# A change to a kernel

A Trainium2 kernel in Tile. Each change is traced through the code before it is run; then its result is given, and at the end why.

## The inputs

From the reference program:

~~~python
D_MODEL = 1024
BATCH = 1
SEQ = 256
DEPTH = 2
GRID_W = 64
CTX_LEN = 256
D_CONV = 512
CONV_K = 31
D_SSD = 512
SSD_HEADDIM = 64
SSD_HEADS = D_SSD // SSD_HEADDIM
SSD_GROUPS = 2
SSD_STATE = 128
SSD_CONV_K = 5
SSD_CHUNK = 128
D_BC = SSD_GROUPS * SSD_STATE
D_XBC = D_SSD + 2 * D_BC
D_MIX = D_CONV + D_SSD
D_IN = 2 * D_CONV + D_SSD + D_XBC + 2 * SSD_HEADS
MOE_GROUPS = 4
MOE_PER_GROUP = 4
N_EXPERTS = MOE_GROUPS * MOE_PER_GROUP
MOE_TOPK = 2
EXPERT_FF = 256
RMS_EPS = 1e-6
LN_EPS = 1e-5
DEPTH_2 = 4
CHUNK = 64
N_MIXERS = 3
EPS = 1e-6
N_FOX = (DEPTH_2 + 2) // 3
N_S5 = (DEPTH_2 + 1) // 3
N_POOL = DEPTH_2 // 3
FOX_HEADS = 16
FOX_HEAD_DIM = D_MODEL // FOX_HEADS
Q_BLOCK = 128
FOX_IN = 3 * D_MODEL + FOX_HEADS
FORGET_BIAS_CENTER = 3.0
S5_GROUP = 16
S5_GROUPS = D_MODEL // S5_GROUP
S5_STATE = 64
S5_DT_MIN = 1e-3
S5_DT_MAX = 1e-1
POOL_WINDOWS = (2, 4, 8, 16)
POOL_GROUPS = len(POOL_WINDOWS)
POOL_WIDTH = D_MODEL // POOL_GROUPS
F32 = jnp.float32
def setup_inputs(seed=0):
    out = dict(first_inputs(seed))
    for name, value in second_inputs(seed + 1).items():
        if name != "x":
            out[name + "_2"] = value
    return out
def setup_inputs(seed=0):
    import zlib
    import numpy as np
    out = dict(_drawn_inputs(seed))
    spreads = {}
    factors = {'g_mix': 3.019,
     'conv_ln_g': 5.606,
     'conv_ln_b': 5.427,
     'ssd_conv_b': 7.797,
     'd_skip': 64.0,
     'ssd_norm_g': 8.363,
     'b_router_group': 39.857,
     'b_router_expert': 27.828,
     's5_a_re_2': 64.0,
     's5_b_re_2': 2.92,
     's5_b_im_2': 2.849,
     's5_c_re_2': 2.9,
     's5_c_im_2': 2.858,
     'pool_b_2': 8.0,
     'g_ffn': 4.906,
     'conv_b': 2.727}
    for name, (base, spread) in spreads.items():
        noise = np.random.default_rng([zlib.crc32(name.encode()), seed]).standard_normal(out[name].shape)
        drawn = base * np.exp(spread * noise) if base else spread * noise
        out[name] = jnp.asarray(drawn.astype(out[name].dtype))
    for name, factor in factors.items():
        out[name] = (out[name] * factor).astype(out[name].dtype)
    return out
~~~

## The kernel

This version passes the check below. Parts that the changes do not touch are left out, as marked.

~~~python
from contextlib import ExitStack
import concourse.bass as bass
import concourse.tile as tile
from concourse import mybir
from concourse._compat import with_exitstack
F32 = mybir.dt.float32
F32R = mybir.dt.float32r
I32 = mybir.dt.int32
BF16 = mybir.dt.bfloat16
AF = mybir.ActivationFunctionType
ALU = mybir.AluOpType
AX = mybir.AxisListType
PSUM = bass.MemoryType.PSUM
P = 128
D = 1024
KC = D // P
T = 256
EPS = 1e-6
LN_EPS = 1e-5
N_EXP = 16
class Net:
    def __init__(self, ctx, tc, inp, out):
        self.ctx, self.tc, self.nc, self.i, self.out = ctx, tc, tc.nc, inp, out
        self.cp = ctx.enter_context(tc.tile_pool(name="consts", bufs=1))
        self.x = self.cp.tile([P, KC, T], F32, name="x")
        self.dp = ctx.enter_context(tc.tile_pool(name="scratch", bufs=1, space=bass.MemoryType.DRAM))
        self.wpool(ctx, 5, 3)
    def mm(self, out, a, b, start, stop):
        self.nc.tensor.matmul(out, a, b, start=start, stop=stop, skip_group_check=True)
    def mm3(self, out, wh, wl, xh, xl, start, stop):
        self.mm(out, wh, xh, start, False)
        self.mm(out, wh, xl, False, False)
        self.mm(out, wl, xh, False, stop)
    def split(self, hi, lo, src, lo_eng=None):
        self.nc.scalar.activation(hi, src, AF.Copy)
        (lo_eng or self.nc.vector).tensor_tensor(lo, src, hi.bitcast(F32), op=ALU.subtract)
    def wpool(self, c, raw, w):
        self.wp = c.enter_context(self.tc.tile_pool(name="weights", bufs=1))
# ... lines 39 to 49 left out
    def consts(self):
# ... lines 51 to 55 left out
        self.ident = cp.tile([P, P], F32, name="ident")
        mask(self.ident, ALU.is_equal)
        self.ones = cp.tile([P, P], F32, name="ones")
        nc.vector.memset(self.ones, 1.0)
# ... lines 60 to 73 left out
        nc.vector.tensor_copy(self.identb, self.ident)
# ... lines 75 to 86 left out
        nc.vector.tensor_copy(self.pick[0:16], self.ident[0:16, 0:16])
        nc.vector.tensor_copy(self.pick[32:48], self.ident[32:48, 32:48])
        self.rsn = self.cp.tile([P, 2 * T], F32, name="rs1")
    def columns(self, name, parts, q):
# ... lines 91 to 93 left out
        at = 0
        for ap, r in parts:
            q.dma_start(t[at:at + r], ap)
            at += r
        ps = self.pm.tile([P, n], F32, name="colps", tag="mm")
        nc.tensor.transpose(ps, t, self.ident[:n, :n])
# ... lines 100 to 102 left out
    def rstd(self, r, ps, n, eps=0):
        self.nc.scalar.activation(r, ps, AF.Sqrt, bias=self.eps[:, eps:eps + 1], scale=1.0 / n)
        self.nc.vector.reciprocal(r, r)
    def block1(self):
        nc, tc, i = self.nc, self.tc, self.i
        with ExitStack() as c1:
# ... lines 109 to 121 left out
            for l in range(2):
                with ExitStack() as c2:
                    self.tmp = c2.enter_context(tc.tile_pool(name="tmp", bufs=1))
                    self.pm = c2.enter_context(tc.tile_pool(name="pm", bufs=8, space=PSUM))
                    self.mmtag, self.t2b = "mm", 5
# ... lines 127 to 136 left out
    def load_x(self):
# ... lines 138 to 141 left out
        ps = self.pm.tile([P, 16], F32, name="c16p", tag="mm")
        nc.tensor.transpose(ps, c16, self.ident[:16, :16])
# ... lines 144 to 151 left out
        self.fill(3)
        xr = []
        for s, name in enumerate(("x", "ctx")):
            xr.append(self.b16("xr", F32, [P, 2, D]))
            nc.sync.dma_start(xr[s], i[name].rearrange("a (j p) d -> p (a j) d", p=P))
        self.params(0, nc.scalar)
        self.fill(3)
        self.ssq_begin(2)
        for k in range(KC):
            ps = self.pm.tile([P, 4, P], F32, name="xps", tag="mm")
            for s in range(2):
                for j in range(2):
                    nc.tensor.transpose(ps[:, 2 * s + j], xr[s][:, j, k * P:(k + 1) * P], self.ident)
# ... lines 165 to 194 left out
    def ada(self, l):
# ... lines 196 to 205 left out
        def turn(b, a0, a1):
# ... lines 207 to 216 left out
            if b != 1 and a0 == 0:
                n, at, gn = (0, 8, "g_mix") if b == 0 else (1, 32, "g_ffn")
# ... lines 219 to 246 left out
    def fill(self, n, hold=False):
        for m in range(n):
            self.hold = hold and m == n - 1
            for g in self.adag:
                if next(g, self) is not self:
                    self.units += 1
                    break
    def vec(self, l, v, k, s):
        return self.AD[l][:, 8 * v + k, s:s + 1]
    def ssq_begin(self, streams):
        self.ssq, self.ssn = self.pm.tile([P, streams * T], F32, name="ssq", tag="mm"), streams
    def ssq_add(self, k):
        n = self.ssn * T
        sq = self.tmp.tile([P, n], F32, name="sq", tag="t2", bufs=self.t2b)
# ... lines 261 to 265 left out
        self.nc.scalar.activation(r, self.ssq, AF.Sqrt, bias=self.eps[:, 0:1], scale=1.0 / D)
        self.nc.vector.reciprocal(r, r)
    def modulated(self, l, which, streams, out_f=None, each=None, xs=None):
# ... lines 269 to 271 left out
        xh, xl = xs or (self.b16("xh"), self.b16("xl"))
        for k in range(KC):
            t = self.tmp.tile([P, n], F32, name="nrm", tag="t2", bufs=self.t2b)
            f = self.tmp.tile([P, n], F32, name="nrmf", tag="t2", bufs=self.t2b) if out_f is None else out_f[:, k, :n]
            for s in range(streams):
                sl = slice(s * T, s * T + T)
                (nc.gpsimd if s and not which else nc.vector).tensor_tensor(t[:, sl], self.hs[s][:, k], r[:, sl], op=ALU.mult)
                nc.scalar.activation(f[:, sl], t[:, sl], AF.Identity, bias=self.vec(l, 3 * which, k, s),
                                     scale=self.A[l][:, which, k, s:s + 1])
# ... lines 281 to 284 left out
    def b16(self, name, dt=F32R, shape=None):
        return self.big.tile(shape or [P, KC, 2 * T], dt, name=name, tag="b16", bufs=5)
    def mixer(self, l):
        nc, i = self.nc, self.i
        last = l == 1
        NS = 1 if last else 2
        NX = T * NS
# ... lines 292 to 304 left out
        xh, xl = self.modulated(l, 0, 2, each=first)
# ... lines 306 to 363 left out
        ssq = self.pm.tile([P, NX], F32, name="ssq", tag="mm")
# ... lines 365 to 373 left out
        ws, ps = {}, {}
# ... lines 375 to 411 left out
        t = lambda n: (pool or self.tmp).tile([x.shape[0]] + shape, F32, name=n, tag=n if pool else "t2", bufs=1 if pool else self.t2b)
        e, u, g, m = t("sp_e"), t("sp_u"), t("sp_g"), t("sp_m")
        nc.scalar.activation(e, x, AF.Abs)
        nc.scalar.activation(e, e, AF.Exp, scale=-1.0)
# ... lines 416 to 484 left out
    def conv_norm(self, l, cz, NX):
        nc, pv = self.nc, self.PV[l]
        t = lambda n: self.tmp.tile([P, NX], F32, name=n, tag="t2", bufs=self.t2b)
        pm = self.pm.tile([P, NX], F32, name="mu", tag="mm")
# ... lines 489 to 491 left out
        nc.scalar.activation(mu, pm, AF.Copy, scale=1.0 / 512)
# ... lines 493 to 495 left out
        ps = self.pm.tile([P, NX], F32, name="ssq", tag="mm")
        for c in range(4):
            sq = t("sq")
# ... lines 499 to 504 left out
        self.rstd(r, ps, 512, eps=1)
# ... lines 506 to 511 left out
    def decays(self, dta, NS):
        nc, tmp, pm = self.nc, self.tmp, self.pm
# ... lines 514 to 538 left out
        for q in range(2):
            nc.scalar.activation(cols[:, q], pc[:, q], AF.Copy, scale=1.0 if q else -1.0)
        return rows, erow, cols
    def scaled(self, j, xbc, xdt, dt):
# ... lines 543 to 545 left out
        for c in range(4):
            nc.tensor.transpose(pt[:, c * P:c * P + P], xbc[:, c, j * P:j * P + P], self.ident)
        for d in range(2):
            nc.vector.tensor_tensor(hd(xdt[:, 2 * j + d]), hd(pt), dt[:, j, 8 * d:8 * d + 8, None].to_broadcast([P, 8, 64]), op=ALU.mult)
    def ssd(self, l, xbc, xdt, cz, dt, dta, rows, NS, ssq, conv, cnorm):
        nc, pv, tmp, pm = self.nc, self.PV[l], self.tmp, self.pm
# ... lines 552 to 554 left out
        st = self.b16("st", F32)
# ... lines 556 to 558 left out
        es = self.b16("es", F32, [P, 4, 6, P])
        def states():
            pw = pm.tile([P, 2, 16], F32, name="pw", tag="mm")
            self.mm(pw[:, 0, 0:8], self.GT, dta[:, 2, 0:8], True, False)
            self.mm(pw[:, 0, 0:8], self.ones, dta[:, 3, 0:8], False, False)
# ... lines 564 to 566 left out
            self.mm(pw[:, 1, 8:16], self.ones, dta[:, 2, 8:16], False, True)
# ... lines 568 to 571 left out
            for j in (2, 3):
                pt = pm.tile([P, 512], F32, name="ptx", tag="mm")
                js = slice(j * P, j * P + P)
                for c in range(4):
                    nc.tensor.transpose(pt[:, c * P:c * P + P], xbc[:, c, js], self.ident)
                for d in range(2):
                    nc.vector.tensor_tensor(hd(xw[:, j - 2, d]), hd(pt), wst[:, j - 2, 8 * d:8 * d + 8, None].to_broadcast([P, 8, 64]), op=ALU.mult)
                pb = pm.tile([P, 2, P], F32, name="ptb", tag="mm")
                for g in range(2):
                    nc.tensor.transpose(pb[:, g], xbc[:, 4 + g, js], self.ident)
                nc.scalar.activation(bt[:, j - 2], pb, AF.Copy)
                yield
            for d in range(2):
                ph = pm.tile([P, 512], F32, name="ph", tag="mm")
                for g in range(2):
                    gs = slice(g * T, g * T + T)
                    for j in range(2):
                        self.mm(ph[:, gs], bt[:, j, g], xw[:, j, d, gs], j == 0 and g == 0, j == 1)
                nc.scalar.activation(h0[:, d], ph, AF.Copy)
                yield
        def finish(s, c):
# ... lines 593 to 595 left out
            sq = tmp.tile([P, T], F32, name="sq", tag="t2", bufs=self.t2b)
            nc.scalar.activation(sq, y, AF.Square)
            return lambda: self.mm(ssq[:, sl], self.ones, sq, c == 0 and s == NS - 1, c == 3)
        def carry(c):
            y, cT = xbc[:, c, 0:T], xbc[:, 6 + c // 2, 0:T]
            pz = pm.tile([P, 2, T], F32, name="pz", tag="mm")
            eA = tmp.tile([P, 2, T], F32, name="eA", tag="t2", bufs=self.t2b)
            for e in range(2):
                pA = pm.tile([P, 2, T], F32, name="pA", tag="mm")
                for d in range(2):
                    h = 8 * d + 2 * c + e
                    self.mm(pA[:, d], self.pick[:, h:h + 1].to_broadcast([P, P]), erow[:, d], d == 0, d == 1)
                hs = slice(64 * e, 64 * e + 64)
                nc.scalar.activation(eA[hs], pA[hs], AF.Copy)
# ... lines 610 to 615 left out
        def head(n, s, c, e):
# ... lines 617 to 623 left out
            for d in range(2):
                self.mm(L[:, 2 * d:2 * d + 2], self.pick[:, 8 * d + h:8 * d + h + 1].to_broadcast([P, P]), RT[s][:, :, d], d == 0, False)
# ... lines 626 to 637 left out
                pys[s, c] = pm.tile([P, T], F32, name="py", tag="mm")
# ... lines 639 to 651 left out
        live, n, before = [], 0, states()
# ... lines 653 to 655 left out
        while todo or live or later:
            if todo:
                live.insert(0, head(n, *todo.pop(0)))
            live = [g for g in live if next(g, self) is not self]
            while sums:
                sums.pop(0)()
            if next(before, self) is self and later:
                s, c = later.pop(0)
                if s == 0:
                    carry(c)
                sums.append(finish(s, c))
            if n < half:
                conv(8)
            elif n == half:
# ... lines 670 to 677 stand in the diff
        for f in sums:
            f()
        for _ in cnorm:
            pass
    def moe_dram(self, c, NT):
        dr = self.dr = c.enter_context(self.tc.tile_pool(name="edram", bufs=1, space=bass.MemoryType.DRAM))
        self.yd = dr.tile([2 * NT, D], F32, name="yd")
        self.ods = dr.tile([NT, N_EXP], I32, name="od"), dr.tile([NT, N_EXP], F32, name="wd")
        return dr
    def zero_rows(self):
# ... lines 688 to 690 left out
        for a in range(8):
            self.nc.gpsimd.dma_start(y[a], z[:, None, :].to_broadcast([P, D // T, T]))
# ... lines 693 to 696 left out
    def moe0(self, cap):
        nc, tc = self.nc, self.tc
        NS, NT, TC = 2, 2 * T, 4
        with ExitStack() as c2:
            self.t2b = 3
            tmp = self.tmp = c2.enter_context(tc.tile_pool(name="etmp", bufs=1))
            td = self.dr.tile([NT, D], F32, name="td")
            pe = self.pm = c2.enter_context(tc.tile_pool(name="pe", bufs=1, space=PSUM))
            self.mmtag = "py"
            ws = self.moe_weights(0)
            f = self.b16("mf", F32)
            tt = self.b16("tt", F32).rearrange("p k (j d) -> p (k j d)", j=1).rearrange("p (j d) -> p j d", j=TC)
            def rows(k, pt):
                (nc.vector.tensor_copy if k % 2 else nc.scalar.copy)(tt[:, :, k * P:k * P + P], pt)
            self.fill(2)
            logits = self.routed(0, NS, f, rows, tmp, pe, 1, (self.b16("xh"), self.b16("xl")))
            xh, xl = self.mod
            for j in range(TC):
                nc.scalar.dma_start(td[j * P:j * P + P], tt[:, j])
            self.fill(6, True)
            r = self.route(TC, logits, tmp, pe)
            slots = self.slots(cap, TC, r, tmp, pe)
            xy = self.b16("xy", F32, [P, 4, D])
            nc.gpsimd.memset(xy[:, 0:2], 0.0)
            next(slots)
            gt = self.b16("gt", F32R, [P, 2, 2, KC, P])
            def gather(e):
                nc.gpsimd.indirect_dma_start(
                    out=xy[:cap, e % 2], out_offset=None, in_=td,
                    in_offset=bass.IndirectOffsetOnAxis(ap=self.slot[e // 4][0][:cap, e % 4:e % 4 + 1], axis=0),
                    bounds_check=NT - 1, oob_is_err=False)
            hl = {}
            def weighted(e):
                wcol = self.slot[3][2][:cap, e % 4:e % 4 + 1]
                def put(py):
                    py = py.rearrange("p a b -> p (a b)")
                    if e % 2 == 0:
                        hl[e // 2] = self.b16("yhl", F32R, [P, 2, 2, D])
                    y = hl[e // 2][:, e % 2]
                    nc.scalar.activation(y[:cap, 0], py[:cap], AF.Copy, scale=wcol)
                    nc.vector.scalar_tensor_tensor(y[:cap, 1], py[:cap], wcol, y[:cap, 0].bitcast(F32), op0=ALU.mult, op1=ALU.subtract)
                return put
            def residual(m, s, ps):
                o = self.hs[s][:, m]
                nc.vector.scalar_tensor_tensor(o, ps, self.vec(0, 5, m, s), o, op0=ALU.mult, op1=ALU.add)
            def written(s):
                y = self.yd.rearrange("(j p k) d -> j p k d", p=P, k=2)
                for j in range(2):
                    nc.sync.dma_start(yt[:, j], y[2 * s + j])
                    for b in range(2):
                        bs = slice(512 * b, 512 * b + 512)
                        nc.gpsimd.tensor_tensor(yt[:, j, 0, bs], yt[:, j, 0, bs], yt[:, j, 1, bs], op=ALU.add)
                yield
                for m in range(KC):
                    px = pe.tile([P, T], F32, name="px", tag="px", bufs=2)
                    for j in range(2):
                        nc.tensor.transpose(px[:, j * P:j * P + P], yt[:, j, 0, m * P:m * P + P], self.ident)
                    residual(m, s, px)
            def added(e0):
                for m in range(KC):
                    px = pe.tile([P, 2 * T], F32, name="px", tag="px", bufs=2)
                    for n in range(4):
                        e, q = e0 + n // 2, n % 2
                        self.mm(px, hl[e // 2][:cap, e % 2, q, m * P:m * P + P], self.oht[e % 4][:cap], n == 0, n == 3)
                    for s in range(NS):
                        residual(m, s, px[:, s * T:s * T + T])
                    yield m
            pend, back = None, None
            for e in range(N_EXP + 1):
# ... lines 766 to 772 stand in the diff
                    _, sidx, wcol, _, _ = self.slot[e // 4]
                    q = slice(e % 4, e % 4 + 1)
# ... lines 775 to 793 stand in the diff
                    next(back, None)
            self.ssq, self.ssn = pe.tile([P, NT], F32, name="ssq", tag="gu", bufs=2), NS
            prev = None
            for m in added(14):
                sq = tmp.tile([P, NT], F32, name="sq", tag="t2", bufs=self.t2b)
                for s in range(NS):
                    nc.scalar.activation(sq[:, s * T:s * T + T], self.hs[s][:, m], AF.Square)
                if m % 2:
# ... lines 802 to 807 stand in the diff
        it = tmp.tile([P, NT], I32, name="iti", tag="t2", bufs=self.t2b)
        nc.gpsimd.iota(it, pattern=[[1, NT]], base=0, channel_multiplier=0)
        itf = tmp.tile([P, NT], F32, name="itf", tag="t2", bufs=self.t2b)
        nc.gpsimd.tensor_copy(itf, it)
        self.oht = [tmp.tile([P, NT], F32R, name=f"oht{q}") for q in range(4)]
        for q in range(4):
            nc.gpsimd.tensor_scalar(self.oht[q][:cap], itf[:cap], self.slot[3][4][:, q:q + 1], None, op0=ALU.is_equal)
    def expert_step(self, cur, pend):
        for g in (cur, pend, cur, pend):
            if g is not None:
                next(g, None)
        return cur
    def overflowed(self, over, TC, NT, xh, xl, ws, tmp, pe, y, raw):
        nc, tc = self.nc, self.tc
        od, wd = self.ods
        with tc.If(over > 0):
            with tc.For_i(0, N_EXP, 1) as e:
                oc = tmp.tile([P, TC], I32, name="oc")
                wc = tmp.tile([P, TC], F32, name="wc")
                for dst, src in ((oc, od), (wc, wd)):
                    nc.sync.dma_start(dst, src[:, bass.ds(e, 1)].rearrange("(j p) a -> p (j a)", p=P), allow_slow_non_contiguous=True)
                one = [a[bass.ds(e, 1)].rearrange("a p k f -> p (a k) f") for a in ws]
                for j in range(TC):
                    js = slice(j * P, j * P + P)
                    for _ in self.expert(xh[:, :, js], xl[:, :, js], P, one, tmp, pe,
                                         self.scattered(y(j), P, wc[:, j:j + 1], oc[:, j:j + 1], NT), raw):
                        pass
    def moe1(self, cap):
        nc, tc = self.nc, self.tc
        NT, TC, G = T, 2, 4
        with ExitStack() as c2, ExitStack() as c3:
            self.t2b = 3
            tmp = self.tmp = c2.enter_context(tc.tile_pool(name="etmp", bufs=1))
            self.moe_dram(c2, NT)
            pa = c2.enter_context(tc.tile_pool(name="pe", bufs=1, space=PSUM))
            pb = c3.enter_context(tc.tile_pool(name="pg", bufs=1, space=PSUM))
            class Banks:
                @staticmethod
                def tile(shape, dt, name, tag=None, bufs=1):
                    tag = tag or name
                    if tag == "ph":
                        tag, bufs = "gu", 2
                    return (pa if tag in ("gu", "py") else pb).tile(shape, dt, name=name, tag=tag, bufs=bufs)
            pe = self.pm = Banks
            self.mmtag = "py"
            ws = self.moe_weights(1)
            y0 = tmp.tile([P, D], F32, name="y", tag="y", bufs=2)
# ... lines 855 to 857 left out
            xh, xl, th, tl = (self.b8(n) for n in ("xh", "xl", "th", "tl"))
            th, tl = (a.rearrange("p k t -> p (k t)").rearrange("p (j d) -> p j d", j=TC) for a in (th, tl))
            f = tmp.tile([P, 2, KC, G * cap], F32, name="mf", tag="gt", bufs=2)
            f = f.rearrange("p a k n -> p (a k n)")[:, :KC * T].rearrange("p (k t) -> p k t", k=KC)
            gts = [tmp.tile([P, 2, KC, G * cap], F32R, name="gt", tag="gt", bufs=2)]
# ... lines 863 to 865 left out
            logits = self.routed(1, 1, f, rows, tmp, pe, 1, (xh, xl))
# ... lines 867 to 869 left out
            oh = []
            def onehot():
                next(slots)
                oh.append(tmp.tile([P, TC, G * cap], F32R, name="ohr", tag="ohr", bufs=2))
                nc.scalar.activation(oh[-1], self.slot[-1][3].rearrange("p j g n -> p j (g n)"), AF.Copy)
            def gather(g, k):
                ks = slice(k * P, k * P + P)
                px = pe.tile([P, G * cap], F32, name="px", bufs=2)
                for j in range(TC):
                    self.mm(px, th[:, j, ks], oh[g][:, j], j == 0, False)
                    self.mm(px, tl[:, j, ks], oh[g][:, j], False, j == TC - 1)
                self.split(gts[g][:, 0, k], gts[g][:, 1, k], px)
            def turned(e):
                o = tmp.tile([P, T], F32R, name=f"oht{e % 4}")
                pt = pe.tile([P, T], F32, name="pot", tag="px", bufs=2)
                es = slice(e % 4 * cap, e % 4 * cap + cap)
                for j in range(TC):
                    nc.tensor.transpose(pt[:cap, j * P:j * P + P], oh[3][:, j, es].bitcast(F32), self.ident)
                nc.scalar.activation(o[:cap], pt[:cap], AF.Copy)
                return o
            onehot()
            over = self.overflow(cap, TC, r, tmp, pe)
# ... lines 892 to 894 left out
            def added(e):
                wcol = self.slot[3][2][:cap, e % 4:e % 4 + 1]
                def put(py):
                    py = py.rearrange("p a b -> p (a b)")
                    y = self.b8("yhl").rearrange("p k t -> p (k t)").rearrange("p (a d) -> p a d", a=2)
                    nc.scalar.activation(y[:cap, 0], py[:cap], AF.Copy, scale=wcol)
# ... lines 901 to 910 left out
            pend = None
            for e in range(N_EXP + 1):
                if e < N_EXP:
                    g, n = divmod(e, G)
                    if n == 0 and g < 3:
                        onehot()
                        gts.append(tmp.tile([P, 2, KC, G * cap], F32R, name="gt", tag="gt", bufs=2))
                    if e < 12:
                        _, sidx, wcol, _, _ = self.slot[g]
                        q = slice(n, n + 1)
                        put = self.scattered(tmp.tile([P, D], F32, name="y", tag="y", bufs=2), cap, wcol[:, q], sidx[:, q], NT)
# ... lines 922 to 924 left out
                    cur = self.expert(gts[g][:, 0, :, es], gts[g][:, 1, :, es], cap, [w[e] for w in ws], tmp, pe, put)
# ... lines 926 to 930 left out
                pend = self.expert_step(cur if e < N_EXP else None, pend)
# ... lines 932 to 937 left out
                if e == 2:
                    self.overflowed(over, TC, NT, xh, xl, ws, tmp, pe, lambda j: tmp.tile([P, D], F32, name="y", tag="y", bufs=2), tmp.tile([P, 2 * D], F32, name="raw0"))
                if e == 13:
                    y = self.yd.rearrange("(j p k) d -> j p k d", p=P, k=2)
                    yt = []
# ... lines 943 to 952 left out
    def tail(self, acc, part, tmp, pe):
        nc, V = self.nc, self.V
        self.prep_begin(V["gg"])
        ssq = pe.tile([P, 2, T], F32, name="ssq", tag="gu", bufs=2)
        prev = None
        for m in range(KC):
# ... lines 959 to 964 left out
            t2 = lambda n: tmp.tile([P, T], F32, name=n, tag="t2", bufs=self.t2b)
# ... lines 966 to 972 left out
        nc.scalar.activation(r, self.rs1, AF.Copy, scale=EPS)
# ... lines 974 to 984 left out
    def gathered(self, t, o, cap, pe):
        nc = self.nc
        gh, gl = o[:, 0], o[:, 1]
        for b in range(2):
            px = pe.tile([P, 4, P], F32, name="px", bufs=2)
# ... lines 990 to 995 left out
    def expert(self, xh, xl, n, ws, tmp, pe, put, rare=None):
# ... lines 997 to 1003 left out
        gu = pe.tile([P, 2, 256], F32, name="gu", bufs=2)
# ... lines 1005 to 1017 left out
        nc.vector.tensor_tensor(hid[:n], hid[:n], gu[:n, 1], op=ALU.mult)
        yield
        ph = pe.tile([P, 2, P], F32, name="ph", bufs=1)
        for f in range(2):
            nc.tensor.transpose(ph[:, f, :n], hid[:n, f * P:f * P + P], self.ident[:n, :n])
# ... lines 1023 to 1026 left out
        rd = raw(ws[2], 2, D)
        py = pe.tile([P, 2, 512], F32, name="py", bufs=1)
        for f in range(2):
            wh, wl = self.piece(rd[:, f], [D])
# ... lines 1031 to 1036 left out
    def first_max(self, v, n, tmp, shape):
# ... lines 1038 to 1041 left out
        b = lambda t: t[:, :, None].to_broadcast([P] + shape)
        nc.vector.tensor_reduce(m, v, axis=AX.X, op=ALU.max)
        nc.vector.tensor_tensor(o, v, b(m), op=ALU.is_equal)
        nc.vector.tensor_tensor(o, o, self.desc[:, None, :].to_broadcast([P] + shape), op=ALU.mult)
# ... lines 1046 to 1048 left out
    def router_weights(self, l):
# ... lines 1050 to 1052 left out
        for n, at in (("group", slice(0, 4)), ("expert", slice(4, 20))):
            nc.sync.dma_start(wr[:, :, at], i[f"w_router_{n}"][l].rearrange("(k p) n -> p k n", p=P))
            nc.sync.dma_start(br[:, at], i[f"b_router_{n}"][l].rearrange("(a n) -> a n", a=1).broadcast_to([P, at.stop - at.start]))
# ... lines 1056 to 1058 left out
    def routed(self, l, NS, f, rows, tmp, pr, nf, xs):
        nc = self.nc
        TC, NT = 2 * NS, NS * T
# ... lines 1062 to 1066 left out
        pl = pr.tile([40, TC * P], F32, name="tmw", tag="gu", bufs=2)
        def each(k, xh, xl):
            pt = pr.tile([P, TC, P], F32, name="xt", tag="px", bufs=2)
            for j in range(TC):
                nc.tensor.transpose(pt[:, j], f[:, k, j * P:j * P + P], self.ident)
            rows(k, pt)
            self.mm(pl, wrs[:, k], xh[:, k, :NT], k == 0, False)
            self.mm(pl, wrs[:, k], xl[:, k, :NT], False, k == KC - 1)
            self.fill(nf)
# ... lines 1076 to 1078 left out
        nc.vector.tensor_tensor(lg, pl[:, :, 0:20], br[:, None, :].to_broadcast([P, TC, 20]), op=ALU.add)
        nc.vector.tensor_tensor(lg, lg, pl[:, :, 20:40], op=ALU.add)
        return lg
    def route(self, TC, lg, tmp, pr):
# ... lines 1083 to 1086 left out
        b4 = lambda t: t[:, :, None].to_broadcast([P, TC, 4])
# ... lines 1088 to 1099 left out
        o44 = og[:, :, :, None].to_broadcast([P, TC, 4, 4])
# ... lines 1101 to 1111 left out
        ws = t1("ws")
        nc.vector.tensor_tensor(ws, m1, m2, op=ALU.add)
        nc.vector.reciprocal(ws, ws)
        nc.vector.tensor_tensor(ws, ws, gp, op=ALU.mult)
        nc.vector.tensor_tensor(m1, m1, ws, op=ALU.mult)
        nc.vector.tensor_tensor(m2, m2, ws, op=ALU.mult)
# ... lines 1118 to 1123 left out
        for dst, src in ((sel, s4), (kk, o2), (comb, w4)):
            nc.vector.tensor_tensor(q16(dst), src[:, :, None, :].to_broadcast([P, TC, 4, 4]), o44, op=ALU.mult)
# ... lines 1126 to 1135 left out
    def slots(self, cap, TC, r, tmp, pr):
# ... lines 1137 to 1139 left out
        G = N_EXP // 4
        c = tmp.tile([P, TC, N_EXP, 7], BF16, name="rc")
# ... lines 1142 to 1144 left out
        nc.gpsimd.tensor_copy(c[:, :, :, 1], ip[:, :, None].to_broadcast([P, TC, N_EXP]))
        for j in range(TC):
            nc.gpsimd.memset(c[:, j, :, 2], float(j))
        nc.vector.tensor_copy(c[:, :, :, 3], kk)
        rest = tmp.tile([P, TC, N_EXP], F32, name="rest")
        nc.vector.tensor_copy(c[:, :, :, 4], comb)
        nc.vector.tensor_tensor(rest, comb, c[:, :, :, 4], op=ALU.subtract)
        nc.vector.tensor_copy(c[:, :, :, 5], rest)
        nc.vector.tensor_tensor(rest, rest, c[:, :, :, 5], op=ALU.subtract)
        nc.vector.tensor_copy(c[:, :, :, 6], rest)
        pm = tmp.tile([P, TC, N_EXP], F32, name="pm1")
        nc.vector.scalar_tensor_tensor(pm, pos, 1.0, sel, op0=ALU.add, op1=ALU.mult)
        nc.vector.tensor_scalar(pm, pm, 1.0, None, op0=ALU.subtract)
        sl = tmp.tile([P, P], I32, name="sli")
        nc.gpsimd.iota(sl, pattern=[[1, P]], base=0, channel_multiplier=0)
        slf = tmp.tile([P, P], F32, name="slf")
        nc.gpsimd.tensor_copy(slf, sl)
        self.slot = []
        for g in range(4):
# ... lines 1164 to 1170 stand in the diff
                for j in range(TC):
                    self.mm(ps[:cap, e], oh[:, j, e], c[:, j, G * g + e], e == 0 and j == 0, j == TC - 1)
            v = tmp.tile([P, G, 7], F32, name=f"slv{g}")[:cap]
            nc.vector.tensor_copy(v, ps[:cap])
            t = lambda n, dt=F32: tmp.tile([P, G], dt, name=f"{n}{g}")[:cap]
            far, row, wcol = t("far"), t("row"), t("wcol")
# ... lines 1177 to 1188 left out
            self.slot.append((gidx, sidx, wcol, oh, place))
            yield
    def overflow(self, cap, TC, r, tmp, pr):
        nc = self.nc
        pos, sel, comb, kk = r
        od, wd = self.ods
        FAR = 1 << 20
        t16 = lambda n: tmp.tile([P, TC, N_EXP], F32, name=n)
        o, r = t16("ov"), t16("ovr")
        nc.vector.tensor_scalar(o, pos, float(cap), None, op0=ALU.is_ge)
        nc.vector.tensor_tensor(o, o, sel, op=ALU.mult)
        n1 = tmp.tile([P, 1], F32, name="ovn")
        nc.vector.tensor_reduce(n1, o, axis=AX.XY, op=ALU.add)
        pn = pr.tile([P, 1], F32, name="pn", tag="ps")
        self.mm(pn, self.ones, n1, True, True)
        cnt = tmp.tile([P, 1], I32, name="cnt")
        nc.vector.tensor_copy(cnt, pn)
        row = tmp.tile([P, TC], I32, name="ovi")
        nc.gpsimd.iota(row, pattern=[[2 * P, TC]], base=0, channel_multiplier=2)
        nc.vector.tensor_tensor(r, kk, row[:, :, None].to_broadcast([P, TC, N_EXP]), op=ALU.add)
        nc.vector.scalar_tensor_tensor(r, r, float(-FAR), o, op0=ALU.add, op1=ALU.mult)
        nc.vector.tensor_scalar(r, r, float(FAR), None, op0=ALU.add)
        ri = tmp.tile([P, TC, N_EXP], I32, name="ovri")
        nc.vector.tensor_copy(ri, r)
        nc.sync.dma_start(od.rearrange("(j p) e -> p j e", p=P), ri)
        nc.sync.dma_start(wd.rearrange("(j p) e -> p j e", p=P), comb)
        return nc.values_load(cnt[0:1, 0:1], min_val=0, max_val=2 * TC * P)
    def block2(self):
        nc, tc, i = self.nc, self.tc, self.i
        with ExitStack() as c1:
            self.tmp = c1.enter_context(tc.tile_pool(name="tmp2", bufs=1))
            self.pm = c1.enter_context(tc.tile_pool(name="pm2", bufs=1, space=PSUM, reuse_waits="tile"))
            with tc.high_priority(offset=-400):
                self.enter2()
            with tc.tile_pool(name="s5p", bufs=1) as self.sp:
                steps = self.s5_setup()
                def aside(n=2):
                    with tc.high_priority(offset=-100):
                        for _ in range(n):
                            next(steps, None)
# ... lines 1229 to 1231 left out
            with tc.tile_pool(name="s5c", bufs=1) as sp:
# ... lines 1233 to 1243 left out
        return self.pm.tile(shape, dt, name="mm", tag="mm", bufs=8)
# ... lines 1245 to 1247 left out
    def b8(self, name, dt=F32R):
        return self.b8p.tile([P, KC, T], dt, name=name, tag="b8", bufs=4)
    def columns2(self, parts, pool):
        nc = self.nc
        n = sum(r for _, r in parts)
        t = self.tmp.tile([n, P], F32, name="colraw", tag="colraw", bufs=1)
        at = 0
        for ap, r in parts:
            nc.gpsimd.dma_start(t[at:at + r], ap)
            at += r
        ps = self.pm.tile([P, n], F32, name="cps", tag="mm", bufs=8)
        nc.tensor.transpose(ps, t, self.ident[:n, :n])
        o = pool.tile([P, n], F32, name="cols")
        nc.vector.tensor_copy(o, ps)
        return o
    def setup2(self):
        nc, i = self.nc, self.i
        v = lambda n: i[n].rearrange("... (k p) -> (... k) p", p=P) if len(i[n].shape) == 1 else i[n].rearrange("l (k p) -> (l k) p", p=P)
        o = self.columns2([(v("mix_norm_g_2"), 32), (v("ffn_norm_g_2"), 32), (i["final_norm_g_2"].rearrange("(k p) -> k p", p=P), 8),
                           (i["g_final"].rearrange("(k p) -> k p", p=P), 8), (v("s5_d_2"), 8), (v("pool_b_2"), 8), (v("pool_scale_2"), 8)], self.cp)
        self.V = dict(mix=[o[:, 8 * q:8 * q + 8] for q in range(4)], ffn=[o[:, 32 + 8 * q:40 + 8 * q] for q in range(4)],
                      final=o[:, 64:72], g1=o[:, 72:80], d=o[:, 80:88], pb=o[:, 88:96], ps=o[:, 96:104])
        self.V["gg"] = self.cp.tile([P, KC], F32, name="gg")
        nc.vector.tensor_tensor(self.V["gg"], self.V["g1"], self.V["mix"][0], op=ALU.mult)
        self.bf = self.cp.tile([16, 2], F32, name="bf")
        for j in range(2):
            nc.gpsimd.dma_start(self.bf[:, j:j + 1], i["fox_b_f_2"][j].rearrange("(h a) -> h a", a=1))
    def enter2(self):
        nc = self.nc
        for k in range(KC):
            nc.vector.scalar_tensor_tensor(self.x[:, k], self.x[:, k], self.V["g1"][:, k:k + 1], self.rs1, op0=ALU.mult, op1=ALU.mult)
    def rstd2(self, ps):
        r = self.tmp.tile([P, T], F32, name="rstd", tag="rstd", bufs=2)
        self.nc.scalar.activation(r, ps, AF.Sqrt, bias=self.eps[:, 0:1], scale=1.0 / D)
        self.nc.vector.reciprocal(r, r)
        return r
# ... lines 1284 to 1287 left out
    def prep(self, k):
        nc = self.nc
        x = self.x[:, k]
        if self.g is not None:
            s = self.g[:, k:k + 1]
            nc.scalar.activation(self.gh[:, k], x, AF.Copy, scale=s)
            nc.vector.scalar_tensor_tensor(self.gl[:, k], x, s, self.gh[:, k].bitcast(F32), op0=ALU.mult, op1=ALU.subtract)
        sq = self.tmp.tile([P, T], F32, name="sq", tag="sq", bufs=3)
        nc.scalar.activation(sq, x, AF.Square)
        if 0 < k < KC - 1:
            nc.gpsimd.tensor_tensor(sq, sq, self.sq, op=ALU.add)
        if k == KC - 1:
            self.sq = self.sq, sq
        else:
            self.sq = sq
    def prep_end(self):
        ps = self.bank([P, T])
        for q in range(2):
            self.mm(ps, self.ones, self.sq[q], q == 0, q == 1)
        self.rs = self.rstd2(ps)
    def ffn(self, l, gnext, lag=3, each=None):
# ... lines 1309 to 1314 left out
        with self.tc.tile_pool(name="ffn", bufs=1) as fp:
# ... lines 1316 to 1330 left out
    def ffn_body(self, fp, w, wd, n, acc, gh, gl, rs, lag):
        nc = self.nc
        downs = []
        for c in range(n // 2):
            r = [self.raw(w[:, :, q * n * P + 256 * c:q * n * P + 256 * c + 256], KC, 256) for q in range(2)]
            rd = self.raw(wd[:, 2 * c:2 * c + 2], 2, D)
            for s in range(2):
                f = 2 * c + s
                gu = self.bank([P, 2, T])
                for q in range(2):
                    wh, wl = self.piece(r[q][:, :, s * P:s * P + P], [KC, P])
                    for k in range(KC):
                        self.mm3(gu[:, q], wh[:, k], wl[:, k], gh[:, k], gl[:, k], k == 0 and q == 0, k == KC - 1)
                t = fp.tile([P, 2, T], F32, name="ft", tag="ft", bufs=2)
                nc.vector.tensor_tensor(t, gu, rs[:, None, :].to_broadcast([P, 2, T]), op=ALU.mult)
# ... lines 1346 to 1355 left out
                downs.append((f, n - 1, *self.piece(rd[:, s], [D], pool=(fp, lag)), ah, al))
        return downs
    def ffn_down(self, acc, m, f, last, dh, dl, ah, al):
        ms = slice(m * P, m * P + P)
        self.mm3(acc[m], dh[:, ms], dl[:, ms], ah, al, f == 0 and m % 2 == 0, f == last)
    def linear(self, ws, src_h, src_l, emit, rest):
        nw = len(ws)
        raws, open_ = [None] * nw, {}
        def part(c, k0, k1):
            m, q = divmod(c, nw)
            if c not in open_:
                if m % 2 == 0:
                    raws[q] = self.raw(ws[q][:, :, m * P:m * P + 256], KC, 256)
# ... lines 1369 to 1373 left out
        for c, k0, k1 in ((0, 0, 7), (1, 0, 7), (None, 0, 0), (2, 0, 3), (None, 0, 0), (2, 3, 7)):
            if c is None:
                next(rest, None)
# ... lines 1377 to 1380 left out
        for m in range(ws[0].shape[2] // P):
# ... lines 1382 to 1384 left out
    def fox(self, j, gnext, aside=None):
        with self.tc.tile_pool(name="fox", bufs=1) as fp:
            oh, ol, rest = self.fox_body(j, fp, aside or (lambda: None))
# ... lines 1388 to 1391 left out
            self.linear([self.i["fox_w_out_2"][j].rearrange("(k p) n -> p k n", p=P)], oh, ol, emit, rest)
            self.prep_end()
    def fox_body(self, j, fp, aside):
# ... lines 1395 to 1399 left out
        nc.gpsimd.dma_start(wf, w[:, :, 3 * D:3 * D + 16])
# ... lines 1401 to 1407 left out
        nc.vector.tensor_scalar(f, f, self.bf[:, j:j + 1], -1.0, op0=ALU.add, op1=ALU.mult)
# ... lines 1409 to 1413 left out
        for q, at in ((0, 0), (1, 0), (2, P)):
# ... lines 1415 to 1437 left out
        oh, ol = self.b8("oh"), self.b8("ol")
        pend = iter(())
        for a in range(4):
            rq = self.raw(w[:, :, 256 * a:256 * a + 256], KC, 256)
            rk = self.raw(w[:, :, D + 256 * a:D + 256 * a + 256], KC, 256)
            for b in range(2):
# ... lines 1444 to 1455 left out
                pend = new
# ... lines 1457 to 1459 left out
        ps = []
# ... lines 1461 to 1524 left out
    def pool_layer(self, ffn, g, gnext):
        with self.tc.tile_pool(name="cnt", bufs=1) as ct:
            self.bands(ct)
            xh, xl = (ct.tile([P, 2, D], F32R, name=n) for n in ("pxh", "pxl"))
            def each(m):
                px = self.bank([P, 2, P])
# ... lines 1531 to 1536 left out
            with self.tc.tile_pool(name="pool", bufs=1) as fp:
# ... lines 1538 to 1542 left out
        ps = self.bank([P, 2])
# ... lines 1544 to 1582 left out
                nc.vector.scalar_tensor_tensor(x[:, m], ps, self.V["ps"][:, m:m + 1], x[:, m], op0=ALU.mult, op1=ALU.add)
                self.prep(m)
        self.prep_end()
    def s5_setup(self):
        nc, i = self.nc, self.i
        v = nc.vector
        NS = 32
        sp = self.sp
        arena, at = sp.tile([P, 4096], F32, name="s5a"), [0]
# ... lines 1592 to 1709 left out
        ps = self.bank([P, KC, 32])
# ... lines 1711 to 1743 left out
    def s5_table(self, sp, su):
        nc = self.nc
        NS = 32
# ... lines 1747 to 1787 left out
    def s5(self, st, gnext):
# ... lines 1789 to 1796 left out
        def state(m, a):
# ... lines 1798 to 1804 left out
            A, B, Z = t("A", [P, 2, P], 3), t("B", [P, 2, P], 3), t("Z", [P, 2, P], 2)
# ... lines 1806 to 1814 left out
            A, B = t("A", [P, 2, P], 3), t("B", [P, 2, P], 3)
# ... lines 1816 to 1865 left out
        self.linear([wg[:, :, q * D:q * D + D] for q in range(2)], yh, yl, emit, drain())
# ... lines 1867 to 1899 left out
~~~

## The check

Each version is built for the chip and then run in the instruction-level simulator with its race detector on. The run must end, and the outputs must be finite and agree with the reference within bounds. A version can fail by a data race, a semaphore race, a deadlock, NaN or inf, wrong values, a read of memory that it has not written, or a refusal by the build. The simulator fills memory that was never written with NaN and refuses most reads of bytes that still belong to an earlier tile. Tile gives a tile its slot at its first write; tiles of one tag take their slots in the order in which the code first writes them, while other ready work may be reordered; a deadlock over slots is found when the kernel is built.

## Change 1, to the kernel above

~~~diff
--- before.py
+++ after.py
@@ -670,8 +670,6 @@
                 conv(1000)
             else:
                 next(cnorm, None)
-            if l == 0 and n < 16:
-                self.fill(1, n == 15)
             if l == 1 and self.units < 88:
                 self.fill(1, self.units == 87)
             n += 1
@@ -766,7 +764,9 @@
                 if e < N_EXP:
                     gather(e)
                     if e == 0:
-                        over = self.overflow(cap, TC, r, tmp, pe)
+                        yt = self.b16("yt", F32, [P, 2, 2, D])
+                        self.overflowed(self.overflow(cap, TC, r, tmp, pe), TC, NT, xh, xl, ws, tmp, pe,
+                                        lambda j: xy[:, 2 + j % 2], yt[:, 0].rearrange("p k d -> p (k d)"))
                     if e % 4 == 1:
                         next(slots, None)
                     gh, gl = self.gathered(xy[:, e % 2], gt[:, e % 2], cap, pe)
@@ -775,19 +775,15 @@
                     put = self.scattered(xy[:, 2 + e % 2], cap, wcol[:, q], sidx[:, q], NT) if e < 12 else weighted(e)
                     cur = self.expert(gh, gl, cap, [w[e] for w in ws], tmp, pe, put)
                 pend = self.expert_step(cur if e < N_EXP else None, pend)
-                if e == 2:
-                    yt = self.b16("yt", F32, [P, 2, 2, D])
-                    self.overflowed(over, TC, NT, xh, xl, ws, tmp, pe, lambda j: xy[:, 2 + j % 2], yt[:, 0].rearrange("p k d -> p (k d)"))
                 if e == 10:
                     self.one_hots(cap, NT, tmp)
                 if e == 13:
                     back = written(0)
                     next(back)
-                if e == 14:
+                if e == 15:
                     next(back, None)
                     back = written(1)
                     next(back)
-                if e == 15:
                     for _ in added(12):
                         pass
                 if e == 16:
@@ -802,6 +798,8 @@
                     nc.gpsimd.tensor_tensor(sq, sq, prev, op=ALU.add)
                     self.mm(self.ssq, self.ones, sq, m == 1, m == KC - 1)
                 prev = sq
+                if m < 8:
+                    self.fill(1, m == 7)
             self.ssq_end()
     def one_hots(self, cap, NT, tmp):
         nc = self.nc
@@ -1164,7 +1162,7 @@
             gs = slice(G * g, G * g + G)
             oh = tmp.tile([P, TC, G, cap], BF16, name="oh")
             for j in range(TC):
-                nc.vector.tensor_tensor(oh[:, j], pm[:, j, gs, None].to_broadcast([P, G, cap]),
+                (nc.gpsimd if j % 2 else nc.vector).tensor_tensor(oh[:, j], pm[:, j, gs, None].to_broadcast([P, G, cap]),
                                         slf[:, None, :cap].to_broadcast([P, G, cap]), op=ALU.is_equal)
             ps = pr.tile([P, G, 7], F32, name="pslot", tag="ps")
             for e in range(G):
~~~

### Trace

1. The diff, in order.
- `ssd`: removes up to 16 `self.fill(1, n == 15)` units for `l == 0`, the last with hold.
- `moe0`, `e == 0`: allocates `yt` (tag `b16`) and emits `overflowed` there, fed directly by `overflow`.
- `moe0`, after `expert_step`: deletes the `e == 2` block; moves the end of `written(0)` and start of `written(1)` from `e == 14` to `e == 15`, before `added(12)`.
- Last loop: adds `self.fill(1, m == 7)` for m 0..7, whose matrix work takes `self.mmtag = "py"`.
- `slots`: odd `j` comparisons go to GpSimd, writing `oh[:, j]` (BF16); this also affects `moe1`.

2. Does `overflowed` at `e == 0` have all its inputs? `xh, xl = self.mod` follows `routed`; `ws = self.moe_weights(0)` comes earlier; `over` is now the return of `self.overflow(cap, TC, r, tmp, pe)`. `overflow` writes `od` and `wd` by DMA before the `values_load`, and the loop reads them through `self.ods`. Both sides are traced DRAM tiles, so Tile orders the loop's loads after the stores. `over` has no other printed reader in the expert loop. The names resolve.

3. Do the `b16` slots work with the new order? There are five slots of 8*512*4 = 16384 bytes. `yt` is 2*2*1024*4 = 16384, the same. Order of first writes: `mf`, `tt`, `xh`, `xl`, then `xy` by `memset`: five taken. Previously `gt` was sixth, in `gathered(0)`, and `yt` seventh, in the If. Now `yt` is sixth, since the If precedes `gathered(0)`, and `gt` is seventh. The two slots come from `mf`, last read by the transposes in `routed`, and `tt`, last read by the `td` stores. Neither depends on `gt` or `yt`. `gather(0)` reads `td`, not `tt`. No cycle forms. `yhl` for e = 12 and 14 are eighth and ninth, taking the slots of `xh` and `xl`, whose last use is the If, now earlier.

4. Could a write in the If meet live data? `lambda j: xy[:, 2 + j % 2]` uses quarters 2 and 3; `gather(0)` fills quarter 0. Expert 0's `put` uses quarter 2 later, and Tile tracks the overlap. `yt[:, 0]` is [P, 2, D], rearranged to [P, 2048] as before. Scatter targets in `yd` differ: an overflowed (token, k) row has no normal slot, and the overflow list sends kept rows to FAR. The moment of the If does not change the row contents. `yd` zeroing stands in `zero_rows`, whose call is not printed; Tile's history of that DRAM tile orders it with any scatter traced after it.

5. PSUM during the If: no expert is open at `e == 0`, whereas at `e == 2` one was half finished. Banks are `gu` 2, `px` 2, `ph` 1, `py` 2 (2*512*4 = 4096 bytes), `ps` 1: eight. `pn` has tag `ps`, copied to `cnt` before the If. This is looser than the old position.

6. The tail by hand. `expert_step` calls `cur, pend, cur, pend`, so expert 11 receives its last calls at e = 12 and expert 13 at e = 14. At e = 13, `written(0)` loads `yt`. At e = 14 nothing now happens. At e = 15 `next(back, None)` runs the eight transposes and `residual(m, 0, px)`; then `written(1)` overwrites `yt`, a write after reads that Tile orders. `added(12)` then reads `hl[6]`, both halves complete, and `oht[0]`, `oht[1]` made at e = 10. At e = 16 the retained `next(back, None)` finishes s = 1. Each contribution is still added exactly once, and only the float addition order moves. `added(14)` reads `hl[7]` after expert 15's last calls.

7. GpSimd comparison: operands are `pm`, here the SBUF tile `pm1`, and `slf`; output is `oh`. All come from `tmp`, so no PSUM operand reaches GpSimd, which the Trainium skill says cannot access PSUM. Shapes are [P, G, cap] on both sides; results 0 and 1 are exact in BF16. With TC = 4, j = 1 and 3 move; in `moe1`, j = 1. The `pslot` matmul reads both engines' slices, and Tile waits for each. The same ALU op already appears in `nc.gpsimd.tensor_scalar(... op0=ALU.is_equal)`; the Trainium skill does not list ops per form.

8. New fills in the last loop: can `py` collide? The open `ssq` holds one `gu` bank, `px` alternates its two, and `py` was read for the last time by expert 15's `put`. A unit may take it freely. The Trainium skill says `first_mm` clears bits bank-wide, so a fill sharing the `ssq` bank would be harmful, but `py` is a different tile in different banks. The hold on m == 7 ends the phase as `self.fill(6, True)` did.

9. Are conditioning values late? Before moe0's `routed` there are 16 fewer units, and 8 fewer by the mixer of layer 1. `modulated` reads `self.A[0][:, 1]` and `vec(0, 3)`. `fill(2)` plus one unit per k feeds this phase, then six more. If units are 128 columns, a layer is 48, which agrees with the limit 88 plus the eight fills in `moe1`'s `routed` making 96. With 32 units before the removed block, moe0 would start at 34 and keep one ahead of column 32 + k, which closes this; with 16 it would read unwritten columns. The generator and the earlier fills are left out, so this stays open.

10. Layer 1 catches up through `if l == 1 and self.units < 88`, which counts units rather than trips, so eight missing units are requested again in as many trips as exist. The number of trips depends on `head`, also left out. A partial `turn` at the m == 7 hold is likewise unseen.

11. Weighing: slot order, PSUM, the moved tail and the GpSimd write all close on printed lines. The riskiest new reads are those of `self.A` and `self.AD` after fewer fills; `self.units < 88` and `fill(2)` with per-k fills speak for them, without full proof. If it fails, a read of unwritten conditioning columns would be first. A pass is the more likely forecast.

Verdict before the run: it passes the check (chance of passing: 66 in 100).

### Result

The version was refused by the build.

~~~text
AssertionError: tensor_tensor on nc.gpsimd: is_equal with in0 dt.float32, in1 dt.float32 and out dt.bfloat16 has no Pool-engine datapath: with a floating-point out the Pool engine runs only pow, or add, subtract and mult on floating-point inputs (neuron-cc: NCC_IBIR766 "the Pool engine only supports pow/add/subtract/mult for float TensorTensor", or NCC_IXCG966 / NCC_IXCG083 when in0 is a 32- or 64-bit integer); use nc.vector.tensor_tensor
  line 1881, in tile_kernel: net.block1()
  line 133, in block1: self.moe0(128)
  line 719, in moe0: next(slots)
  line 1165, in slots: (nc.gpsimd if j % 2 else nc.vector).tensor_tensor(oh[:, j], pm[:, j, gs, None].to_broadcast([P, G, cap]),
~~~

## Trying a fix

Step 7 of the trace examined this comparison and missed the fault. The build refuses `tensor_tensor` on `nc.gpsimd` with `is_equal`, `in0` and `in1` in float32 and `out` in bfloat16: for a floating-point output that form has only pow, add, subtract and mult. In `slots`, `pm` and `slf` are F32 and `oh` is BF16. The first `next(slots)` in `moe0` traces j = 0 on Vector, then j = 1 picks `nc.gpsimd` through `if j % 2`, the line that the change introduced. The precedent that step 7 cites in `one_hots` is a `tensor_scalar`, another form, so it proves nothing here. `moe1` runs the same line. A repair can supply an engine that has this comparison. Vector takes the whole broadcast form and is the engine the message names; only this faulty line goes back. The other printed GpSimd `tensor_tensor` calls use add or mult.

~~~diff
--- before.py
+++ after.py
@@ -1163,5 +1163,5 @@
             oh = tmp.tile([P, TC, G, cap], BF16, name="oh")
             for j in range(TC):
-                (nc.gpsimd if j % 2 else nc.vector).tensor_tensor(oh[:, j], pm[:, j, gs, None].to_broadcast([P, G, cap]),
+                nc.vector.tensor_tensor(oh[:, j], pm[:, j, gs, None].to_broadcast([P, G, cap]),
                                         slf[:, None, :cap].to_broadcast([P, G, cap]), op=ALU.is_equal)
             ps = pr.tile([P, G, 7], F32, name="pslot", tag="ps")
~~~

Every `is_equal` comparison of `slots` now runs on Vector, as in the passing kernel, so this refusal ends for both `moe0` and `moe1` and no space total changes. The build stopped early, so the rest is untested. The main risk is the sixteen `fill` units taken from `ssd`: `modulated` in `moe0` may read `self.A[0][:, 1]` before its turn, and layer 1 starts eight units short. That risk weighs heavily. Chance of passing: 42 in 100.

The patched version passed the check.

The run confirms that the build accepts the two-tensor comparison on Vector and that the rest of the change passes with it; the patched version was not run on a chip. The patch cures the fault for the check, in both layers, since `moe0` and `moe1` share the line. It gives up the odd-`j` share that was to go to GpSimd. The feared reads after fewer fills did not fail. No run tested the moved blocks or fills alone.

## Why change 1 failed

The rule that decides the case is that legality on Pool belongs to the instruction form together with its operation and its dtypes. It comes from the build's message alone. What protected these lines before the change was that every `j` in `slots` used `nc.vector`.

Broadcast shapes, the exactness of 0 and 1 and the absence of a PSUM operand do not bear on it.

On a chip. The build refuses this version, so no program exists and nothing reaches a chip.

The trace in hindsight. Step 7 went wrong, and step 11 then counted the GpSimd write as closed. Step 7 leaned on "The same ALU op already appears in `nc.gpsimd.tensor_scalar(... op0=ALU.is_equal)`", which is another instruction, comparing a tensor with a scalar operand. Its acceptance was assumed to carry over to two tensors.

The printed code held a warning. Each printed `nc.gpsimd.tensor_tensor` uses `ALU.mult` or `ALU.add` (in `modulated`, `written`, `prep` and the last loop of `moe0`), while the printed two-tensor `is_equal` in `first_max` and the old one in `slots` stand on `nc.vector`. That does not prove the rule, but it left the new use without support.

Step 6 also miscounts: resuming `written(0)` emits KC * 2 = 16 transposes, not eight. Its remark that the float addition order moves is also wrong: in both versions stream 0 gets `written(0)`, `added(12)`, `added(14)`, and stream 1 gets `added(12)`, `written(1)`, `added(14)`. Step 3 lists `tt` before `xh` and `xl`, but `rows` writes `tt` inside `each(k, xh, xl)`, which reads `xh` and `xl` and does not write them, so they are written first; its finding of no cycle does not rest on that order.

The open question of step 9, fewer fills in `ssd`, did not decide this result, because the build stopped before any value was computed. The patched version keeps those fewer fills and passed, so in the check they caused no unwritten read. The unit counts that step 9 supposed still rest on left-out lines.

To carry over. When a change moves a two-tensor operation to GpSimd, check the ALU op together with the input and output dtypes for `tensor_tensor` itself. An accepted `tensor_scalar` with the same op is no evidence. With a floating-point output the build accepts only pow, or add, subtract and mult on floating-point inputs, so `is_equal` is refused.
